# A change to a kernel

A Trainium2 kernel in Tile. Each change is traced through the code before it is run; then its result is given, and at the end why.

## The inputs

From the reference program:

~~~python
D_MODEL = 1024
BATCH = 1
SEQ = 512
DEPTH = 1
DEC_BATCH = 8
DEC_SEQ = 4
PAST_LEN = 2048
PAGE_SIZE = 128
A_HEADS = 8
A_KV = 2
A_REP = A_HEADS // A_KV
A_HD = 64
CMP_BLOCK = 32
CMP_STRIDE = 16
SEL_BLOCK = 64
TOP_N = 16
WINDOW = 512
Q_BLOCK = 128
N_BUCKETS = 32
MAX_DIST = 2048
M_HEADS = 4
M_HD = 128
M_CHUNK = 64
G_HEADS = 4
G_HD = 128
G_CHUNK = 64
CONV_W = 4
W_A = A_HEADS * A_HD
W_M = M_HEADS * M_HD
W_G = G_HEADS * G_HD
N_BRANCH = 3
EPS = 1e-6
NEG = -1e30
IN_SPLITS = (
    ('a_q', W_A),
    ('a_kv', 3 * 2 * A_KV * A_HD),
    ('a_gate', A_HEADS * 3),
    ('a_z', W_A),
    ('m_qkv', 3 * W_M),
    ('m_if', 2 * M_HEADS),
    ('m_o', W_M),
    ('m_z', W_M),
    ('g_qkv', 3 * W_G),
    ('g_ab', 2 * G_HEADS),
    ('g_z', W_G),
    ('merge', N_BRANCH * D_MODEL),
)
N_IN = sum(w for _, w in IN_SPLITS)
kernel_name = 'hybrid_nsa_mlstm_gdn_step'
~~~

The reference program's inputs, by name, type and shape:

~~~text
x_prompt: float32 [1, 512, 1024]
x_sample: float32 [8, 4, 1024]
cache_cmp_kv: float32 [1, 160, 128, 2, 2, 64]
cache_sel_kv: float32 [1, 160, 128, 2, 2, 64]
cache_win_kv: float32 [1, 8, 512, 2, 2, 64]
state_mlstm_C: float32 [1, 8, 4, 128, 128]
state_mlstm_n: float32 [1, 8, 4, 128]
state_mlstm_m: float32 [1, 8, 4]
state_gdn_S: float32 [1, 8, 4, 128, 128]
state_gdn_conv: float32 [1, 8, 3, 1536]
page_table: int32 [8, 16]
norm_g: float32 [1, 1024]
w_in: float32 [1, 1024, 9512]
a_qn: float32 [1, 64]
a_kn: float32 [1, 3, 64]
a_cmp_wk: float32 [1, 2, 32, 64, 64]
a_cmp_wv: float32 [1, 2, 32, 64, 64]
rel_bias: float32 [32, 8]
m_bi: float32 [1, 4]
m_bf: float32 [1, 4]
m_hn: float32 [1, 128]
g_conv: float32 [1, 4, 1536]
g_A_log: float32 [1, 4]
g_dt_bias: float32 [1, 4]
g_hn: float32 [1, 128]
w_branch: float32 [1, 3, 512, 1024]
w_out: float32 [1, 1024, 1024]
~~~

## The kernel

This version passes the check below. Parts that the changes do not touch are left out, as marked.

~~~python
import math
from contextlib import ExitStack, contextmanager
import numpy as np
import concourse.bass as bass
import concourse.tile as tile
from concourse import mybir
from concourse._compat import with_exitstack
F32 = mybir.dt.float32
R32 = mybir.dt.float32r
I32 = mybir.dt.int32
AF = mybir.ActivationFunctionType
ALU = mybir.AluOpType
AX = mybir.AxisListType
PSUM = bass.MemoryType.PSUM
DRAM = bass.MemoryType.DRAM
D = 1024
T = 512
NB = 8
NT = 4
NS = NB * NT
N = T + NS
HF = N // 2
QT = N // 4
# ... lines 24 to 30 left out
A2 = 4096
# ... lines 32 to 36 left out
LOW = 100000
# ... lines 38 to 46 left out
def _col_order():
# ... lines 48 to 55 left out
    cols = list(misc)
# ... lines 57 to 74 left out
def _consts():
# ... lines 76 to 95 left out
    lt = (p % 32)[:, None] < i32[None]
# ... lines 97 to 117 left out
    nm = np.zeros((128, 2, 32))
# ... lines 119 to 135 left out
    for t in range(4):
# ... lines 137 to 142 left out
        bb = _bucket(np.concatenate([dsel, dwin, dnew, dcmp]))
# ... lines 144 to 149 left out
def _layout(i):
# ... lines 151 to 155 left out
    cols = np.array(_col_order())
# ... lines 157 to 215 left out
def tile_step(ctx: ExitStack, tc: tile.TileContext, A, O):
# ... lines 217 to 221 left out
    pj = pool("pj", 2, space=PSUM)
    psa = ExitStack()
    pa, pc = [psa.enter_context(tc.tile_pool(name=n, bufs=b, space=PSUM)) for n, b in (("pa", 4), ("pc", 2))]
    dr = pool("dr", 1, space=DRAM)
    ctr = {}
    def nm(base):
        ctr[base] = ctr.get(base, 0) + 1
        return f"{base}_{ctr[base]}"
    def cpt(name, shape, dt=F32):
        return cp.tile(shape, dt, tag=name, name=name)
    arena = cpt("arena", [128, AC])
    B2, B3 = A1 + 1, A1 + A2 + 2
    tiles = [(B3, arena)]
    holes = [(B3, AC)]
    def lend(o, t, w):
        tiles.append((o, t))
        holes.insert(0, (o, w))
        holes.sort()
# ... lines 240 to 242 left out
    class Reg:
        def __init__(self, cols, end=False):
            if end:
                i = max(i for i, (o, w) in enumerate(holes) if w >= cols)
                o, w = holes[i]
                holes[i] = (o, w - cols)
                self.o, self.w, self.u = o + w - cols, cols, 0
                return
            for i, (o, w) in enumerate(holes):
                if w >= cols:
                    holes[i] = (o + cols, w - cols)
                    self.o, self.w, self.u = o, cols, 0
                    return
            raise ValueError(f"arena: {cols} columns in {holes}")
        def cols(self, a, b):
            o, t = max((x for x in tiles if x[0] <= self.o), key=lambda x: x[0])
            return t[:, self.o - o + a:self.o - o + b]
        def t(self, *shape):
            w = math.prod(shape)
            if self.u + w > self.w:
                raise ValueError(f"region of {self.w} columns: {self.u} + {w}")
            a = self.cols(self.u, self.u + w)
            self.u += w
            if len(shape) == 1:
                return a
            k = "abcd"[:len(shape)]
            return a.rearrange("p (" + " ".join(k) + ") -> p " + " ".join(k), **{c: n for c, n in zip(k, shape)})
        def ring(self, n, *shape):
            ts_ = [self.t(*shape) for _ in range(n)]
            st = [0]
            def nxt():
                st[0] += 1
                return ts_[(st[0] - 1) % n]
            return nxt
        def free(self):
            holes.append((self.o, self.w))
            holes.sort()
            out = []
            for o, w in holes:
                if out and out[-1][0] + out[-1][1] == o:
                    out[-1] = (out[-1][0], out[-1][1] + w)
                else:
                    out.append((o, w))
            holes[:] = [h for h in out if h[1]]
    def pat(shape=(128, 512)):
        return pa.tile(list(shape), F32, tag="pa", name=nm("pa"))
# ... lines 289 to 291 left out
    def C(name, *shape):
        o, w = _CI[name]
        a = cst[:, o:o + w]
        if shape:
            pat_ = "p (" + " ".join("abcd"[:len(shape)]) + ") -> p " + " ".join("abcd"[:len(shape)])
            a = a.rearrange(pat_, **{"abcd"[k]: shape[k] for k in range(len(shape))})
        return a
    ident = C('ident')
    def tr(out, in_):
        k = in_.shape[0]
        nc.tensor.transpose(out, in_, ident[:k, :k])
# ... lines 303 to 306 left out
    X = Reg(8 * N + 2 * N + N)
# ... lines 308 to 311 left out
    id32r = rp.tile([128, 32], R32, tag="id32r", name="id32r")
# ... lines 313 to 335 left out
        nc.scalar.copy(out=wh[:, :k, :], in_=wr[:, :k, :])
# ... lines 337 to 343 left out
            p = pj.tile([128, HF], F32, tag="pj", name=nm("pj"))
# ... lines 345 to 353 left out
        for _ in gemm_steps(wt, mh, ml, k, sink, rot):
# ... lines 355 to 359 left out
    def proj(j, sink):
# ... lines 361 to 371 left out
    pss = pat()
# ... lines 373 to 401 left out
    nc.scalar.copy(out=rb[:, :T], in_=pb)
# ... lines 403 to 406 left out
        nc.scalar.copy(out=xh[:, k, :], in_=xn)
# ... lines 408 to 468 left out
    def za_tile(t):
        z = yield from silu2(J_AZ + t)
        nc.gpsimd.dma_start(out=zd[0, t], in_=z)
    def zg_tile(t):
        z = yield from silu2(J_GZ + t)
        nc.gpsimd.dma_start(out=zd[2, t], in_=z)
    def zm_tile(t):
# ... lines 476 to 486 left out
    queue = []
    job = []
# ... lines 489 to 494 left out
    def fill(n):
        while n > 0 and (job or queue):
            while len(job) < AHEAD and queue:
                prime()
            try:
                n -= not next(job[0][1])
            except StopIteration:
                job.pop(0)
    @contextmanager
    def low(n=LOW):
        p = tc.cur_priority
        tc.cur_priority = p + n
        yield
        tc.cur_priority = p
# ... lines 509 to 543 left out
    nc.scalar.copy(out=cl[Lr], in_=gp[32:36, :])
# ... lines 545 to 590 left out
    gs = dr.tile([9, 4, N], F32, tag="gs", name="gs")
# ... lines 592 to 614 left out
    gpk = cpt("gpk", [128, 4, 2, 8])
    pk = pat()
    for c in range(8):
        for h2 in range(2):
            nc.tensor.matmul(pk[h2 * 64:(h2 + 1) * 64, c * 36:(c + 1) * 36], lhsT=gq[:, c * 64:(c + 1) * 64],
                             rhs=ident[:36, :36], start=True, stop=True)
    for h2 in range(2):
        hs = slice(h2 * 64, h2 * 64 + 64)
# ... lines 623 to 628 left out
    KV_ = Reg(12 * N + 2 * QT, True)
    vTt = [KV0.t(N), KV_.t(N), KV_.t(N)]
    rwr, sqr = KV_.ring(7, N), KV_.ring(3, N)
# ... lines 632 to 634 left out
    pss = pc.tile([128, 512], F32, tag="pc", name="pss")
    def sums(ps, lhsT, sq, s, first, last):
        for q in range(s.start // QT, s.stop // QT):
            nc.tensor.matmul(ps[32 * q:32 * q + 32, :QT], lhsT=lhsT, rhs=sq[:, q * QT:q * QT + QT], start=first, stop=last)
# ... lines 639 to 664 left out
    lend(0, tp.tile([128, A1], F32, tag="low", name="low"), A1)
    lps = ExitStack()
    lend(B2, lps.enter_context(tc.tile_pool(name="lp", bufs=1)).tile([128, A2], F32, tag="low2", name="low2"), A2)
    KVR, KVR2 = Reg(1024), Reg(3072)
    NA = Reg(6 * N + 2 * 5 * 128 + 128 + 32 + 128 + 512)
    kTt = [KV0.t(N), NA.t(N), NA.t(N)]
    qT = [NA.t(N) for r in range(4)]
    def rsq(ps, scale, bias, v):
        nc.vector.tensor_scalar(out=v[:, 0], in0=ps[:, :QT], scalar1=scale, scalar2=bias, op0=ALU.mult, op1=ALU.add)
        nc.scalar.activation(out=v[:, 1], in_=v[:, 0], func=AF.Sqrt)
        nc.vector.reciprocal(out=v[:, 0], in_=v[:, 1])
        for q in range(4):
            r, c = slice(32 * q, 32 * q + 32), slice(q * QT, q * QT + QT)
            nc.scalar.copy(out=hl_[r, 0, c], in_=v[r, 0])
            nc.vector.tensor_tensor(out=hl_[r, 1, c], in0=v[r, 0], in1=hl_[r, 0, c].bitcast(F32), op=ALU.subtract)
    def spread(p, lt, h):
        for k in range(2):
            nc.tensor.matmul(p[:, :HF], lhsT=lt, rhs=hl_[:, k, h * HF:h * HF + HF], start=(k == 0), stop=(k == 1))
# ... lines 683 to 687 left out
    for t in range(7):
        dst = kTt[t] if t < 3 else qT[t - 3]
# ... lines 690 to 702 left out
        nc.scalar.copy(out=vtm[b][:, :4, :], in_=p.rearrange("p (a b) -> p a b", b=128))
# ... lines 704 to 736 left out
    for src, d in ((RBt.rearrange("p b r -> p (b r)"), rb2), (V(VREL, 8), vr2)):
        nc.scalar.copy(out=d[:, 0, :], in_=src)
        nc.vector.tensor_tensor(out=d[:, 1, :], in0=src, in1=d[:, 0, :].bitcast(F32), op=ALU.subtract)
    for k in range(2):
        nc.scalar.copy(out=hl_[:32, k, :512], in_=ohp_[:32, k * 512:k * 512 + 512])
# ... lines 742 to 744 left out
        nc.scalar.copy(out=btt[:8, k, 544 - 544 * k:1056 - 544 * k], in_=p[:8, :])
# ... lines 746 to 748 left out
        nc.scalar.copy(out=hl_[:, k, :w], in_=ohs_[:, c:c + w])
# ... lines 750 to 752 left out
        nc.scalar.copy(out=bias[:, c:c + w], in_=p[:, :w])
# ... lines 754 to 769 left out
        for j, (w_, src) in enumerate(zip(wkv, (kTt[0], vTt[0]))):
# ... lines 771 to 780 left out
    nc.scalar.copy(out=kc[:, :31], in_=p[:, :31])
# ... lines 782 to 835 left out
    last_ld = [None, None, None]
    def cmp_set(S):
        acc = pc.tile([128, 512], F32, tag="pc", name=nm("cacc"))
# ... lines 839 to 915 left out
        oc = pc.tile([128, 512], F32, tag="pc", name=nm("oc"))
# ... lines 917 to 970 left out
        last_ld[2] = nc.scalar.copy(out=t, in_=p.rearrange("p (s r) -> p s r", s=4))
# ... lines 972 to 984 left out
        acc = pc.tile([128, 512], F32, tag="pc", name=nm("sacc"))
# ... lines 986 to 1033 left out
        acc = pc.tile([128, 512], F32, tag="pc", name=nm("wacc"))
# ... lines 1035 to 1059 left out
    pa, pc, pg = pool("pa2", 3, space=PSUM), pool("pc2", 1, space=PSUM), pool("pg", 2, space=PSUM)
    def pgt():
        return pg.tile([128, 512], F32, tag="pg", name=nm("pg"))
# ... lines 1063 to 1065 left out
    ks_ = ExitStack()
# ... lines 1067 to 1077 left out
    PC = Reg(2 * (512 + 32))
    PS = Reg(2 * 3 * 512)
    ptc = [None, None]
    for g in range(2):
        tcb, sc_, pc_ = PS.t(512), PS.t(512), PS.t(4, 4, 32)
# ... lines 1083 to 1108 left out
        nc.scalar.copy(out=ptc[g], in_=p)
    PS.free()
    PR = Reg(4 * 512 + 5 * 512 + 7 * 512 + 2 * 512 + 8 * 8)
# ... lines 1112 to 1118 left out
    def att(r, trp):
        acc = pc.tile([128, 512], F32, tag="pc", name=nm("pacc"))
# ... lines 1121 to 1127 left out
        for i in range(4):
# ... lines 1129 to 1131 left out
            for b in (1, 2):
                ps = [pat() for g in range(2)]
# ... lines 1134 to 1162 left out
        nc.scalar.copy(out=ost, in_=acc)
# ... lines 1164 to 1178 left out
    ML_ = Reg(1536 + 512 + 2 * 512 + 4 * 132 + 512 + 2 * 4 * 132 + 512 + 16 * 4, True)
# ... lines 1180 to 1182 left out
    kwr, hmr, csr = ML_.ring(1, 4, 128), ML_.ring(1, 4, 128), ML_.ring(2, 4, 132)
    dn, rec, ssq, rst = [ML_.t(16) for _ in range(4)]
    bc1 = lambda a, P_: a.rearrange("(o h) t -> o h t", o=1).to_broadcast([P_, 4, a.shape[-1]])
    nc.sync.dma_start(out=qts, in_=bc1(gs[2][:, T:], 128))
# ... lines 1187 to 1191 left out
    for c in range(4):
        cs = slice(c * 128, c * 128 + 128)
# ... lines 1194 to 1196 left out
        nc.sync.dma_start(out=mb, in_=bc1(gs[1][:, cs], 128))
        if c:
            qt = qtr()
            nc.sync.dma_start(out=qt, in_=bc1(gs[2][:, cs], 128))
            for h in range(4):
                nc.gpsimd.tensor_tensor(out=qt[:, h, :], in0=qt[:, h, :], in1=mc[:, h, :], op=ALU.mult)
        p = pgt()
        for h in range(4):
            nc.tensor.matmul(p[:, h * 128:h * 128 + 128], lhsT=mc[:, 4 + h, :], rhs=mc[:, h, :], start=True, stop=True)
        for h in range(4):
            nc.vector.scalar_tensor_tensor(out=e[:, h, :], in0=mb[:, h, :], scalar=gtm[:, c, h:1 + h], in1=C('mtri'),
                                           op0=ALU.subtract, op1=ALU.max)
        nc.scalar.activation(out=e, in_=e, func=AF.Exp, scale=-1.0)
        nc.vector.tensor_tensor(out=e, in0=e, in1=p.rearrange("p (h t) -> p h t", h=4), op=ALU.mult)
        p = pgt()
        for h in range(4):
            tr(p[:, h * 128:h * 128 + 128], mc[:, 4 + h, :])
        nc.vector.tensor_tensor(out=kw, in0=p.rearrange("p (h d) -> p h d", h=4),
                                in1=gtm[:, c, 16:20].unsqueeze(2).to_broadcast([128, 4, 128]), op=ALU.mult)
        p = pgt()
        for h in range(4):
            tr(p[:, h * 128:h * 128 + 128], mc[:, 8 + h, :])
        nc.scalar.copy(out=va[:, :, :128], in_=p.rearrange("p (h d) -> p h d", h=4))
        for h0 in (0, 2):
            p = pgt()
            pv_ = p[:, :258].rearrange("p (h e) -> p h e", h=2)
            for h in (h0, h0 + 1):
                nc.tensor.matmul(pv_[:, h - h0, :], lhsT=e[:, h, :], rhs=va[:, h, :129], start=True, stop=(c == 0))
                if c:
                    nc.tensor.matmul(pv_[:, h - h0, :], lhsT=qt[:, h, :], rhs=Cp[:, h, :129], start=False, stop=True)
            i = c * 4 + h0
            nc.scalar.activation(out=dn[:, i:i + 2].unsqueeze(2), in_=pv_[:, :, 128:129], func=AF.Abs)
            nc.vector.tensor_tensor(out=dn[:, i:i + 2], in0=dn[:, i:i + 2], in1=gtm[:, c, 12 + h0:14 + h0], op=ALU.max)
            nc.vector.reciprocal(out=rec[:, i:i + 2], in_=dn[:, i:i + 2])
            nc.vector.tensor_tensor(out=hm[:, h0:h0 + 2, :], in0=pv_[:, :, :128],
                                    in1=rec[:, i:i + 2].unsqueeze(2).to_broadcast([128, 2, 128]), op=ALU.mult)
        Cn = csr()
        for h0 in (0, 2):
            p = pgt()
            pv_ = p[:, :258].rearrange("p (h e) -> p h e", h=2)
            for h in (h0, h0 + 1):
                nc.tensor.matmul(pv_[:, h - h0, :], lhsT=kw[:, h, :], rhs=va[:, h, :129], start=True, stop=True)
            if c == 0:
                nc.scalar.copy(out=Cn[:, h0:h0 + 2, :129], in_=pv_)
            else:
                for h in (h0, h0 + 1):
                    nc.vector.scalar_tensor_tensor(out=Cn[:, h, :129], in0=Cp[:, h, :129], scalar=bcol[:, 0, h, c:c + 1],
                                                   in1=pv_[:, h - h0, :], op0=ALU.mult, op1=ALU.add)
        Cp = Cn
        i4 = slice(c * 4, c * 4 + 4)
        head_norm(hm, 128, 4, ssq[:, i4], rst[:, i4], e)
        p = pgt()
        for h in range(4):
            tr(p[:, h * 128:h * 128 + 128], hm[:, h, :])
        nc.scalar.copy(out=kw, in_=p.rearrange("p (h t) -> p h t", h=4))
        nc.scalar.dma_start(out=od[1, :, :, cs].rearrange("h p n -> p h n"), in_=kw)
    nc.sync.dma_start(out=O['mCp'].rearrange("h d e -> d h e"), in_=Cp[:, :, :128])
    mnp = cpt("mnp", [128, 4])
    nc.gpsimd.tensor_copy(out=mnp.unsqueeze(2), in_=Cp[:, :, 128:129])
    nc.sync.dma_start(out=O['mnp'], in_=mnp)
    ML_.free()
    HB = NB // 2
    MS = Reg(HB * 4 * 132 + 1056 + HB * 129 + 132 + 3 * 128 + 32 * 3 + 64 + 8, True)
# ... lines 1260 to 1264 left out
    for h in range(4):
        nc.sync.dma_start(out=e_s[Hq(h)], in_=gs[1, h:h + 1, T:].to_broadcast([32, 32]))
    nc.vector.tensor_scalar(out=e_s, in0=e_s, scalar1=gS_[:, 0:1], scalar2=None, op0=ALU.subtract)
    nc.vector.tensor_tensor(out=e_s, in0=e_s, in1=C('stri'), op=ALU.max)
    nc.scalar.activation(out=e_s, in_=e_s, func=AF.Exp, scale=-1.0)
# ... lines 1270 to 1273 left out
    p = pgt()
# ... lines 1275 to 1277 left out
    p = pgt()
    for i, m in enumerate((mk_, mv_)):
# ... lines 1280 to 1283 left out
    nc.scalar.copy(out=vas[:, :128], in_=p[:, 128:256])
    po = pgt()
    for b0 in (0, HB):
# ... lines 1287 to 1294 left out
        nc.vector.tensor_tensor(out=vm, in0=vas[:, :129].unsqueeze(1).to_broadcast([128, HB, 129]),
                                in1=C('bsel')[:, b0:b0 + HB].unsqueeze(2).to_broadcast([128, HB, 129]), op=ALU.mult)
        for b in range(0, HB, 2):
            for h in range(4):
                p = pgt()
                nc.tensor.matmul(p[:, :258], lhsT=kws[Hq(h)], rhs=vm[Hq(h), b:b + 2, :].rearrange("p b e -> p (b e)"), start=True, stop=True)
                s4 = Cs[:, b:b + 2, h, :129]
                nc.gpsimd.tensor_tensor(out=s4, in0=s4, in1=bcol[:, 0, h, 4 + b0 + b:6 + b0 + b].unsqueeze(2).to_broadcast([128, 2, 129]), op=ALU.mult)
                nc.vector.tensor_tensor(out=s4, in0=s4, in1=p[:, :258].rearrange("p (b e) -> p b e", b=2), op=ALU.add)
        nc.scalar.dma_start(out=O['mCs'][b0:b0 + HB].rearrange("b h d e -> d (b h) e"),
# ... lines 1305 to 1308 left out
    nc.scalar.activation(out=s8[:, 0:1], in_=po[:, 128:129], func=AF.Abs)
    nc.vector.tensor_tensor(out=s8[:, 0:1], in0=s8[:, 0:1], in1=gS_[:, 3:4], op=ALU.max)
    nc.vector.reciprocal(out=s8[:, 1:2], in_=s8[:, 0:1])
    nc.vector.tensor_scalar(out=h_s, in0=po[:, :128], scalar1=s8[:, 1:2], scalar2=None, op0=ALU.mult)
    head_norm(h_s.unsqueeze(1), 128, 1, s8[:, 2:3], s8[:, 3:4], sq_s.unsqueeze(1))
    p = pgt()
    tr(p[:, :128], h_s)
    nc.scalar.copy(out=h_s, in_=p[:, :128])
    nc.scalar.dma_start(out=od[1, :, :, T:].rearrange("h p n -> p h n"), in_=h_s.rearrange("p (h t) -> p h t", h=4))
    nc.sync.dma_start(out=O['mns'], in_=n1)
    MS.free()
    MLq.free()
# ... lines 1321 to 1326 stand in the diff
    thr, zr, tpr = TP.ring(1, N), TP.ring(2, N), TP.ring(1, N)
    KQ = gqt[:, :4096].rearrange("p (a c q h i) -> p a c q h i", a=2, c=8, q=2, h=2)
    KQh = lambda h, q: KQ[:, h // 2, :, q, h % 2, :]
    KQs = gqt[:, 4096:].rearrange("p (h i) -> p h i", h=4)
    gvT = GV.t(4, N)
    gvf = gvT.rearrange("p h n -> p (h n)")
    gvp = gvf[:, :2048].rearrange("p (a c h i) -> p a c h i", a=2, c=8, h=2)
    gvs = gvf[:, 2048:].rearrange("p (h n) -> p h n", h=4)
    rawr, cvr = CV.ring(2, 572), CV.ring(3, 572)
    gst, gco, gcs_ = CV.t(12, NB, 3), CV.t(12, 3), CV.t(12, NB, 3)
    nc.scalar.dma_start(out=gst, in_=A['gcv'])
    cvw = V(VCONV, 48).rearrange("p (t j) -> p t j", j=4)
    def g_tile(t):
# ... lines 1340 to 1344 left out
        def sink(s, p):
            if s.start == 0:
                nc.scalar.copy(out=rw[:, 3:3 + HF], in_=p)
            else:
                nc.scalar.copy(out=rw[:, 3 + HF:515], in_=p[:, :T - HF])
                nc.vector.tensor_copy(out=rs[:, :, 3:7], in_=p[:, T - HF:].rearrange("p (b x) -> p b x", x=4))
        yield from proj_steps(J_G + t, sink)
        nc.gpsimd.tensor_copy(out=gco[:, t], in_=rw[:, 512:515])
        nc.gpsimd.tensor_copy(out=gcs_[:, t], in_=rs[:, :, 4:7])
        cv = cvr()
        nc.scalar.activation(out=cv[:, :568], in_=rw[:, :568], func=AF.Copy, scale=cvw[:, t, 0:1])
        for j in range(1, 4):
            nc.vector.scalar_tensor_tensor(out=cv[:, :568], in0=rw[:, j:j + 568], scalar=cvw[:, t, j:j + 1], in1=cv[:, :568],
                                           op0=ALU.mult, op1=ALU.add)
        th = cvr()
        nc.scalar.activation(out=th[:, :568], in_=cv[:, :568], func=AF.Tanh, scale=0.5)
        h = t % 4
        if t < 8:
            o = 64 * (t < 4)
            dp, dsm = KQh(h, int(t < 4)), KQs[:, h, o // 2:o // 2 + 32]
        else:
            dp, dsm = gvp[:, h // 2, :, h % 2, :], gvs[:, h]
        sm_ = lambda x: x[:, 515:571].rearrange("p (b x) -> p b x", x=7)[:, :, :4]
        nc.vector.scalar_tensor_tensor(out=dp, in0=th[:, :T].rearrange("p (c i) -> p c i", i=64), scalar=1.0,
# ... lines 1369 to 1412 stand in the diff
    SG = Reg(4096 + 1024 + 9 * 128 + 64 * 2 + 16)
    Sg = SG.t(NB, 4, 128)
    kM = [KM.t(4 * 256 + 32) for _ in range(2)]
    vm = SG.t(NB, 128)
    v_s, k_s, r_s, br, xs, o_s, sq_s, D_s, A_s = [SG.t(128) for _ in range(9)]
    ng_s, sc8 = SG.t(32), SG.t(8)
    for b in range(0, NB, 2):
        nc.sync.dma_start(out=Sg[:, b:b + 2].rearrange("p b h e -> p (b h) e"),
                          in_=A['gS'][b:b + 2].rearrange("b h d e -> d (b h) e"))
    for h in range(4):
        nc.sync.dma_start(out=ng_s[32 * h:32 * h + 32, :], in_=gs[5, h:h + 1, T:].to_broadcast([32, 32]))
    for q in range(2):
        nc.gpsimd.memset(kM[q], 0.0)
        for h in range(4):
            nc.gpsimd.tensor_copy(out=kM[q][:, h * 256:h * 256 + 288].rearrange("p (b x) -> p b x", x=36)[:, :, :4],
                                  in_=KQs[:, h, q * 32:q * 32 + 32].rearrange("p (b t) -> p b t", t=4))
    Dt, aTs, At = D_s[:, :32], D_s[:, 32:64], A_s[:, :32]
    nc.vector.tensor_scalar(out=Dt, in0=ng_s, scalar1=gS_[:, 5:6], scalar2=None, op0=ALU.subtract)
    nc.vector.tensor_tensor(out=Dt, in0=Dt, in1=C('stri'), op=ALU.max)
    nc.scalar.activation(out=Dt, in_=Dt, func=AF.Exp, scale=-1.0)
    p = pgt()
    for h in range(4):
        nc.tensor.matmul(p[Hq(h), :64], lhsT=KQs[:, h, 0:32], rhs=KQs[:, h, :], start=True, stop=True)
    nc.vector.tensor_tensor(out=At, in0=p[:, :32], in1=Dt, op=ALU.mult)
    nc.vector.tensor_tensor(out=At, in0=At, in1=C('sstrict'), op=ALU.mult)
    nc.vector.tensor_tensor(out=aTs, in0=p[:, 32:64], in1=Dt, op=ALU.mult)
    p = pgt()
    for h in range(4):
        nc.tensor.matmul(p[Hq(h), :128], lhsT=gvs[:, h], rhs=ident, start=True, stop=True)
    for h in range(4):
        nc.tensor.matmul(p[Hq(h), 128:256], lhsT=KQs[:, h, 0:32], rhs=ident, start=True, stop=True)
    nc.scalar.mul(out=v_s, in_=p[:, :128], mul=0.5)
    nc.vector.tensor_scalar(out=k_s, in0=p[:, 128:256], scalar1=gS_[:, 7:8], scalar2=None, op0=ALU.mult)
    p = pgt()
# ... lines 1447 to 1459 left out
    for it in range(3):
        p = pgt()
# ... lines 1462 to 1465 left out
    p = pgt()
# ... lines 1467 to 1470 left out
    p = pgt()
    tr(p[:, :128], o_s)
    nc.vector.tensor_copy(out=ogs, in_=p[:, :128].rearrange("p (h t) -> p h t", h=4))
    nc.vector.tensor_tensor(out=vm, in0=xs.unsqueeze(1).to_broadcast([128, NB, 128]),
                            in1=C('bsel').unsqueeze(2).to_broadcast([128, NB, 128]), op=ALU.mult)
    for b4 in range(0, NB, 4):
        for h in range(4):
            p = pgt()
            nc.tensor.matmul(p, lhsT=k_s[Hq(h)], rhs=vm[Hq(h), b4:b4 + 4, :].rearrange("p b e -> p (b e)"), start=True, stop=True)
            s4 = Sg[:, b4:b4 + 4, h, :]
            nc.gpsimd.tensor_tensor(out=s4, in0=s4, in1=bcol[:, 1, h, 8 + b4:12 + b4].unsqueeze(2).to_broadcast([128, 4, 128]), op=ALU.mult)
            nc.vector.tensor_tensor(out=s4, in0=s4, in1=p.rearrange("p (b e) -> p b e", b=4), op=ALU.add)
        nc.sync.dma_start(out=O['gSs'][b4:b4 + 4].rearrange("b h d e -> d (b h) e"),
# ... lines 1484 to 1507 stand in the diff
        z = gzr()
# ... lines 1509 to 1628 stand in the diff
        Sn = Sr()
        for hp in range(2):
            for h2 in range(2):
                nc.tensor.matmul(pS[h2][:, hp * 128:hp * 128 + 128], lhsT=kpk[H2(h2), hp, c, :], rhs=vn[H2(h2), hp, :], start=True, stop=True)
        for hp in range(2):
            for h2 in range(2):
                h = hp * 2 + h2
                if c == 0:
                    nc.vector.tensor_copy(out=Sn[:, h, :], in_=pS[h2][:, hp * 128:hp * 128 + 128])
                else:
# ... lines 1639 to 1653 stand in the diff
                i4 = slice((c // 4 * 2 + hp) * 4, (c // 4 * 2 + hp) * 4 + 4)
                head_norm(o_[:, hp, c4:c + 1, :], 128, 4, ssq[:, i4], rst[:, i4], vpk[:, hp, c4:c + 1, :])
                p = pat()
                for k in range(4):
                    tr(p[:, k * 128:k * 128 + 128], o_[:, hp, c4 + k, :])
                for h2 in range(2):
                    z = gvT[:, hp * 2 + h2, c4 * 64:c4 * 64 + 256]
                    nc.vector.scalar_tensor_tensor(
# ... lines 1662 to 1667 stand in the diff
    TP.u = 0
    tmr, mzr, mor = TM.ring(3, N), TP.ring(2, N), TP.ring(2, N)
    oh_, ol_ = [None], [None]
    def put(c, s, src, e=nc.gpsimd):
        nc.scalar.copy(out=oh_[0][:, c, s], in_=src)
        e.tensor_tensor(out=ol_[0][:, c, s], in0=src, in1=oh_[0][:, c, s].bitcast(F32), op=ALU.subtract)
    def merge(i, first):
        for j in range(8):
            tm = tmr()
            nc.sync.dma_start(out=tm, in_=mgd[i * 8 + j])
            def sink(s, p):
# ... lines 1679 to 1685 left out
    MPR.free()
    for i, sc_ in ((0, 0.5), (1, hns[:, 1:2])):
        oh_[0], ol_[0] = xh[:, 4 * i:4 * i + 4, :], xl[:, 4 * i:4 * i + 4, :]
        for t in range(4):
            if i == 0:
                z = gaT[t]
            else:
# ... lines 1693 to 1695 left out
                nc.vector.scalar_tensor_tensor(out=z, in0=z, scalar=sc_, in1=o, op0=ALU.mult, op1=ALU.mult)
            put(t, slice(0, N), z, nc.vector if t % 2 == i else nc.gpsimd)
        merge(i, i == 0)
        if i == 0:
            for s in (slice(0, 256), slice(256, 512), slice(512, N)):
# ... lines 1701 to 1704 left out
    XR = Reg(3 * N)
    xrr = XR.ring(3, N)
    for j in range(8):
        k = (j + 4) % 8
        nc.scalar.mul(out=xh[:, k, :], in_=yacc[:, j, :], mul=0.5)
        nc.vector.scalar_tensor_tensor(out=xl[:, k, :], in0=yacc[:, j, :], scalar=0.5, in1=xh[:, k, :].bitcast(F32),
                                       op0=ALU.mult, op1=ALU.subtract)
    for j in range(8):
        xr = xrr()
        nc.sync.dma_start(out=xr, in_=A['xT'][:, j, :])
        def sink(s, p):
            nc.vector.tensor_tensor(out=xr[:, s], in0=xr[:, s], in1=p, op=ALU.add)
            if j == 7:
                nc.sync.dma_start(out=O['yT'][j][:, s], in_=xr[:, s])
# ... lines 1719 to 1721 left out
        else:
            ps = [pj.tile([128, HF], F32, tag="pj", name=nm("pj")) for h in range(2)]
            ops = [(w[i > 1], (xh, xl, xh)[i], c) for c in range(8) for i in range(3)]
            for i, (wt, m, c) in enumerate(ops):
                for h in range(2):
                    nc.tensor.matmul(ps[h], lhsT=wt[:, c, :], rhs=m[:, (c + 4) % 8, h * HF:h * HF + HF], start=(i == 0), stop=(i == 23))
            for h in range(2):
                sink(slice(h * HF, h * HF + HF), ps[h])
        if j < 7:
            nc.sync.dma_start(out=O['yT'][j], in_=xr)
def _kernel(inputs):
# ... lines 1733 to 1736 left out
    A, O, arrays = {}, {}, {}
    for n, a in arr.items():
        arrays[f"in_{n}_dram"] = a
        A[n] = nc.dram_tensor(f"in_{n}_dram", a.shape, mybir.dt.from_np(a.dtype), kind="ExternalInput").ap()
    for n, s in _OUTS:
        O[n] = nc.dram_tensor(f"out_{n}_dram", s, F32, kind="ExternalOutput").ap()
    with tile.TileContext(nc, schedule_with_timeline_sim=True) as tc:
        tile_step(tc, A, O)
    r = _run(nc, [arrays], core_ids=[0]).results[0]
    return _collect({n: r[f"out_{n}_dram"] for n, _ in _OUTS})
def _collect(r):
# ... lines 1748 to 1757 left out
    out += [r['gcp'].transpose(2, 1, 0).reshape(1, 1, 3, 1536), r['gcs'].transpose(2, 3, 1, 0).reshape(1, NB, 3, 1536)]
# ... lines 1759 to 1761 left out
~~~

## The check

Each version is built for the chip and then run in the instruction-level simulator with its race detector on. The run must end, and the outputs must be finite and agree with the reference within bounds. A version can fail by a data race, a semaphore race, a deadlock, NaN or inf, wrong values, a read of memory that it has not written, or a refusal by the build. The simulator fills memory that was never written with NaN and refuses most reads of bytes that still belong to an earlier tile. Tile gives a tile its slot at its first write; tiles of one tag take their slots in the order in which the code first writes them, while other ready work may be reordered; a deadlock over slots is found when the kernel is built. The race detector takes semaphore waits and drains, with what follows from them, as order. Queue order serves between TensorE's matmuls and transposes, except in the row-tile case below; on another engine it does not order a compute instruction's write after an earlier compute instruction's read, whatever the distance. It also counts as data races, when nothing orders them, two engines on one PSUM bank and 32-partition quadrant, reads included; two matmuls from different row tiles of one tiling mode into one bank and quadrant; and two Pool instructions in which different Q7 cores both read or both write the same 16 partitions, the cores being counted from each operand's start partition. A wait on an engine's compute instruction covers its earlier compute instructions. Most reads of SBUF or PSUM bytes last written under another tensor's name are refused, padding included.

## Change 1, to the kernel above

~~~diff
--- before.py
+++ after.py
@@ -1321,6 +1321,20 @@
     for r in range(ATTN, 4):
         att(r, pgt)
     nc.gpsimd.memset(hl_.bitcast(F32), 0.0)
+    ks_.close()
+    PR.free()
+    PC.free()
+    NA.free()
+    lend(B2, pool("lp2", 1).tile([128, A2], F32, tag="low3", name="low3"), A2)
+    W1 = Reg(2048)
+    ZB = Reg(4 * 256)
+    W2, W3 = Reg(2 * 1024), Reg(4 * 1024)
+    Dm = W1.t(2, 8, 64)
+    Bp, aT = [W2.t(2, 8, 64) for _ in range(2)]
+    T3, T4, T5, bb = [W3.t(2, 8, 64) for _ in range(4)]
+    Zb, Zy, Zp, Yc = [ZB.t(16, 16) for _ in range(4)]
+    flat = lambda a: a.rearrange("p h c i -> p (h c) i")
+    H2 = lambda h2: slice(h2 * 64, h2 * 64 + 64)
     CV = Reg(2 * 572 + 3 * 572 + 288 + 36 + 288)
     GV = Reg(4 * N, True)
     TP = Reg(4 * N, True)
@@ -1369,44 +1383,150 @@
                                        in1=cv[:, :T].rearrange("p (c i) -> p c i", i=64), op0=ALU.add, op1=ALU.mult)
         nc.vector.scalar_tensor_tensor(out=dsm.rearrange("p (b x) -> p b x", x=4), in0=sm_(th), scalar=1.0, in1=sm_(cv),
                                        op0=ALU.add, op1=ALU.mult)
-    queue[:0] = [('g-proj', g_tile, t) for t in range(12)]
-    with tc.issue_after(last_ld[2].ins):
+    def g_tiles(ts):
+        queue[:0] = [('g-proj', g_tile, t) for t in ts]
         while any(q[0] == 'g-proj' for q in queue + job):
             fill(1)
-    nc.sync.dma_start(out=O['gcp'], in_=gco)
-    nc.sync.dma_start(out=O['gcs'], in_=gcs_)
-    CV.free()
     LG = Reg(2 * N + 2 * QT)
-    sqr = LG.ring(2, N)
-    pss = pj.tile([128, HF], F32, tag="pj", name=nm("pj"))
-    for t in range(8):
-        h, o, sq = t % 4, 64 * (t < 4), sqr()
-        s4 = sq.rearrange("p (q x) -> p q x", q=4)
-        nc.scalar.activation(out=s4[:, :, :128].rearrange("p q (c i) -> p q c i", c=2),
-                             in_=KQh(h, o // 64).rearrange("p (q c) i -> p q c i", q=4), func=AF.Square)
-        nc.scalar.activation(out=s4[:, :, 128:], in_=KQs[:, h, o // 2:o // 2 + 32].rearrange("p (q x) -> p q x", q=4), func=AF.Square)
-        sums(pss, C('gsum')[:, 8 - t:40 - t], sq, slice(0, N), t == 0, t == 7)
-    rsq(pss, C('gsc'), C('gbi'), LG.t(2, QT))
-    for t in range(8):
-        h, o = t % 4, 64 * (t < 4)
-        lt = id32r[:, t:t + 1].to_broadcast([128, 128])
-        for q in (0, 2):
-            p = pat()
-            spread(p, lt, q // 2)
-            p = p[:, :2 * QT].rearrange("p (q x) -> p q x", q=2)
-            dp = KQh(h, o // 64)[:, 2 * q:2 * q + 4].rearrange("p (q c) i -> p q c i", q=2)
-            nc.vector.tensor_tensor(out=dp, in0=dp, in1=p[:, :, :128].rearrange("p q (c i) -> p q c i", c=2), op=ALU.mult)
-            dsm = KQs[:, h, o // 2 + 8 * q:o // 2 + 8 * q + 16].rearrange("p (q x) -> p q x", q=2)
-            nc.vector.tensor_tensor(out=dsm, in0=dsm, in1=p[:, :, 128:], op=ALU.mult)
-    LG.free()
-    ks_.close()
-    PR.free()
-    PC.free()
-    NA.free()
-    lend(B2, pool("lp2", 1).tile([128, A2], F32, tag="low3", name="low3"), A2)
+    sqr, lgg = LG.ring(2, N), LG.t(2, QT)
+    def g_norm(ts):
+        pss = pj.tile([128, HF], F32, tag="pj", name=nm("pj"))
+        for t in ts:
+            h, o, sq = t % 4, 64 * (t < 4), sqr()
+            s4 = sq.rearrange("p (q x) -> p q x", q=4)
+            nc.scalar.activation(out=s4[:, :, :128].rearrange("p q (c i) -> p q c i", c=2),
+                                 in_=KQh(h, o // 64).rearrange("p (q c) i -> p q c i", q=4), func=AF.Square)
+            nc.scalar.activation(out=s4[:, :, 128:], in_=KQs[:, h, o // 2:o // 2 + 32].rearrange("p (q x) -> p q x", q=4), func=AF.Square)
+            sums(pss, C('gsum')[:, 8 - t:40 - t], sq, slice(0, N), t == ts[0], t == ts[-1])
+        rsq(pss, C('gsc'), C('gbi'), lgg)
+        for t in ts:
+            h, o = t % 4, 64 * (t < 4)
+            lt = id32r[:, t:t + 1].to_broadcast([128, 128])
+            for q in (0, 2):
+                p = pat()
+                spread(p, lt, q // 2)
+                p = p[:, :2 * QT].rearrange("p (q x) -> p q x", q=2)
+                dp = KQh(h, o // 64)[:, 2 * q:2 * q + 4].rearrange("p (q c) i -> p q c i", q=2)
+                nc.vector.tensor_tensor(out=dp, in0=dp, in1=p[:, :, :128].rearrange("p q (c i) -> p q c i", c=2), op=ALU.mult)
+                dsm = KQs[:, h, o // 2 + 8 * q:o // 2 + 8 * q + 16].rearrange("p (q x) -> p q x", q=2)
+                nc.vector.tensor_tensor(out=dsm, in0=dsm, in1=p[:, :, 128:], op=ALU.mult)
     hns = cpt("hns", [128, 2])
     nc.vector.tensor_scalar(out=hns[:, 0:1], in0=V(VGHN), scalar1=0.5, scalar2=None, op0=ALU.mult)
     nc.vector.tensor_scalar(out=hns[:, 1:2], in0=V(VMHN), scalar1=0.25, scalar2=None, op0=ALU.mult)
+    with tc.issue_after(last_ld[2].ins):
+        g_tiles(range(4, 8))
+    g_norm(range(4, 8))
+    for h2 in range(2):
+        hs = slice(h2 * 64, h2 * 64 + 64)
+        for dst, q in ((Dm, 5), (bb, 8)):
+            src = gs[q].rearrange("(o a b) t -> o a b t", o=1, b=2)[:, :, h2, :T]
+            nc.sync.dma_start(out=dst[hs].rearrange("p h c i -> p h (c i)"), in_=src.to_broadcast([64, 2, T]))
+    gb = lambda q: gpk[:, q].rearrange("p h c -> p (h c)").unsqueeze(2)
+    nc.vector.tensor_tensor(out=flat(Dm), in0=flat(Dm), in1=gb(0).to_broadcast([128, 16, 64]), op=ALU.subtract)
+    nc.vector.tensor_tensor(out=flat(Dm), in0=flat(Dm), in1=C('gtri').unsqueeze(1).to_broadcast([128, 16, 64]), op=ALU.max)
+    nc.scalar.activation(out=Dm, in_=Dm, func=AF.Exp, scale=-1.0)
+    Db = T3
+    nc.vector.tensor_tensor(out=flat(Db), in0=flat(Dm), in1=gb(3).to_broadcast([128, 16, 64]), op=ALU.mult)
+    def k_by(q, ev):
+        for hp in range(2):
+            p = pat()
+            pv_ = p.rearrange("p (c i) -> p c i", c=8)
+            for c in range(8):
+                for h2 in range(2):
+                    nc.tensor.matmul(pv_[H2(h2), c, :], lhsT=KQ[:, hp, c, 0, h2, :], rhs=KQ[:, hp, c, q, h2, :], start=True, stop=True)
+            ev(hp, pv_)
+    k_by(0, lambda hp, p: nc.vector.tensor_tensor(out=Bp[:, hp], in0=p, in1=Db[:, hp], op=ALU.mult))
+    bd = dr.tile([128, 16, 64], F32, tag="bd", name="bd")
+    bd2 = dr.tile([128, 16, 16], F32, tag="bd2", name="bd2")
+    nc.sync.dma_start(out=bd, in_=flat(Bp))
+    for k in range(8):
+        nc.sync.dma_start(out=Zb[k * 16:k * 16 + 16],
+                          in_=bd[k * 16:k * 16 + 16, :, (k % 4) * 16:(k % 4) * 16 + 16].rearrange("j k i -> k j i"))
+    zf = lambda a: a.rearrange("p a b -> p (a b)")
+    nc.vector.tensor_scalar(out=zf(Zb), in0=zf(Zb), scalar1=-1.0, scalar2=None, op0=ALU.mult)
+    nc.gpsimd.memset(zf(Zy), 0.0)
+    for z_ in (Zb, Zy):
+        nc.vector.memset(zf(z_)[:, 0:256:17], 1.0)
+    for j in range(14, -1, -1):
+        m = 16 - j
+        pr_ = zf(Zp)[:, :m * m].rearrange("p (i k) -> p i k", k=m)
+        nc.vector.tensor_tensor(out=pr_, in0=Zb[:, j, j:].unsqueeze(1).to_broadcast([128, m, m]),
+                                in1=Zy[:, j:, j:].rearrange("p k i -> p i k"), op=ALU.mult)
+        nc.vector.tensor_reduce(out=Zy[:, j, j:], in_=pr_, axis=AX.X, op=ALU.add)
+    for k in range(8):
+        nc.sync.dma_start(out=bd2[k * 16:k * 16 + 16].rearrange("j k i -> k j i"), in_=Zy[k * 16:k * 16 + 16])
+    nc.sync.dma_start(out=Yc, in_=bd2)
+    Y = T3
+    nc.vector.tensor_tensor(out=flat(Y).rearrange("p k (q i) -> p k q i", q=4),
+                            in0=Yc.unsqueeze(2).to_broadcast([128, 16, 4, 16]),
+                            in1=C('blk16').rearrange("p (o q u) -> p o q u", o=1, u=1).to_broadcast([128, 16, 4, 16]), op=ALU.mult)
+    def diag(lhs, rhs, ev):
+        for hp in range(2):
+            p = pat()
+            pv_ = p.rearrange("p (c i) -> p c i", c=8)
+            for c in range(8):
+                for h2 in range(2):
+                    nc.tensor.matmul(pv_[H2(h2), c, :], lhsT=lhs[H2(h2), hp, c, :],
+                                     rhs=rhs[H2(h2)] if len(rhs.shape) == 2 else rhs[H2(h2), hp, c, :],
+                                     start=True, stop=True)
+            ev(hp, pv_)
+    YT, (P1, Bm) = W1.t(2, 8, 64), (T4, T5)
+    diag(Y, C('id64'), lambda hp, p: nc.scalar.copy(out=YT[:, hp], in_=p))
+    for lev, msk in enumerate(('off16', 'off32')):
+        nc.gpsimd.tensor_tensor(out=flat(Bm), in0=flat(Bp), in1=C(msk).unsqueeze(1).to_broadcast([128, 16, 64]), op=ALU.mult)
+        diag(Bm, YT, lambda hp, p: nc.scalar.copy(out=P1[:, hp], in_=p))
+        if lev == 0:
+            diag(Y, P1, lambda hp, p: nc.vector.tensor_tensor(out=YT[:, hp], in0=YT[:, hp], in1=p, op=ALU.add))
+        diag(P1, Y, lambda hp, p: nc.vector.tensor_tensor(out=Y[:, hp], in0=Y[:, hp], in1=p, op=ALU.add))
+    nc.vector.tensor_tensor(out=flat(Y), in0=flat(Y), in1=flat(bb), op=ALU.mult)
+    g_tiles((0, 1, 2, 3, 8, 9, 10, 11))
+    nc.sync.dma_start(out=O['gcp'], in_=gco)
+    nc.sync.dma_start(out=O['gcs'], in_=gcs_)
+    g_norm(range(4))
+    LG.free()
+    CV.free()
+    queue += [('z-a', za_tile, t) for t in range(4)] + [('z-g', zg_tile, t) for t in range(4)]
+    queue += [('z-m', zm_tile, t) for t in range(4)]
+    with low():
+        fill(9999)
+    k_by(1, lambda hp, p: nc.vector.tensor_tensor(out=aT[:, hp], in0=p, in1=Dm[:, hp], op=ALU.mult))
+    ZB.free()
+    VP = Reg(2048 * 2 + 1024 + 512 + 64)
+    vpk, kpk = VP.t(2, 8, 128), VP.t(2, 8, 128)
+    Sr, vnr = VP.ring(2, 4, 128), VP.ring(2, 2, 128)
+    neG, rst, ssq = VP.t(2, 8), VP.t(16), VP.t(16)
+    EG = Reg(1024)
+    eg = EG.t(2, 8, 64)
+    for hp in range(2):
+        nc.sync.dma_start(out=eg.rearrange("p h c i -> p h (c i)"),
+                          in_=gs[6, 2 * hp:2 * hp + 2, :T].rearrange("(o h) t -> o h t", o=1).to_broadcast([128, 2, T]))
+        for h2 in range(2):
+            nc.gpsimd.tensor_tensor(out=KQ[:, hp, :, 1, h2, :], in0=KQ[:, hp, :, 1, h2, :], in1=eg[:, h2], op=ALU.mult)
+    EG.free()
+    nc.vector.tensor_scalar(out=neG, in0=gpk[:, 1], scalar1=-1.0, scalar2=None, op0=ALU.mult)
+    kne = W3.cols(1024, 3 * 1024).rearrange("p (h c e) -> p h c e", h=2, c=8)
+    for src in (None, KQ):
+        for hp in range(2):
+            for c4 in range(0, 8, 4):
+                p = pat()
+                pv_ = p.rearrange("p (c x) -> p c x", c=4)
+                for c in range(4):
+                    lt = gvp[:, hp, c4 + c] if src is None else KQ[:, hp, c4 + c, 0]
+                    tr(pv_[:, c, :], lt.rearrange("p h i -> p (h i)"))
+                if src is None:
+                    nc.scalar.mul(out=vpk[:, hp, c4:c4 + 4, :], in_=pv_, mul=0.5)
+                else:
+                    for dst, sc_ in ((kne, neG[:, hp, c4:c4 + 4]), (kpk, gpk[:, 2, hp, c4:c4 + 4])):
+                        nc.vector.tensor_tensor(out=dst[:, hp, c4:c4 + 4, :], in0=pv_,
+                                                in1=sc_.unsqueeze(2).to_broadcast([128, 4, 128]), op=ALU.mult)
+    nW = [a.rearrange("p (c h i) -> p c h i", c=8, h=2) for a in (W2.cols(0, 1024), W1.cols(1024, 2048))]
+    for hp in range(2):
+        ps = [pgt() for _ in range(2)]
+        for c in range(8):
+            for h2 in range(2):
+                nc.tensor.matmul(ps[h2][:, c * 64:c * 64 + 64], lhsT=kne[H2(h2), hp, c, :], rhs=Y[H2(h2), hp, c, :], start=True, stop=True)
+        for h2 in range(2):
+            nc.scalar.copy(out=nW[hp][:, :, h2, :], in_=ps[h2].rearrange("p (c i) -> p c i", c=8))
     OG = Reg(4 * NS)
     ogs = OG.t(4, NS)
     KM = Reg(2 * (1024 + 32))
@@ -1484,24 +1604,9 @@
                           in_=Sg[:, b4:b4 + 4].rearrange("p b h e -> p (b h) e"))
     SG.free()
     KM.free()
-    queue += [('z-a', za_tile, t) for t in range(4)] + [('z-g', zg_tile, t) for t in range(4)]
-    queue += [('z-m', zm_tile, t) for t in range(4)]
-    with low():
-        fill(6 * len(queue) + 24 + 6 * len(job))
     YA = Reg(8 * N, True)
     yacc = YA.t(8, N)
     TM = Reg(3 * N, True)
-    W1 = Reg(1024)
-    ZB = Reg(4 * 256)
-    W2, W3 = Reg(2 * 1024), Reg(4 * 1024)
-    Dm = W1.t(2, 8, 64)
-    Bp, aT = [W2.t(2, 8, 64) for _ in range(2)]
-    T3, T4, T5, bb = [W3.t(2, 8, 64) for _ in range(4)]
-    VP = Reg(2048 * 2 + 1024 + 1024 + 64)
-    vpk, kpk = VP.t(2, 8, 128), VP.t(2, 8, 128)
-    Sr = VP.ring(2, 4, 128)
-    rr, vnr = VP.ring(2, 2, 128), VP.ring(2, 2, 128)
-    neG, rst = VP.t(2, 8), VP.t(16)
     GA, GZ = Reg(4 * N), Reg(N)
     gaT, gzr = [GA.t(N) for _ in range(4)], GZ.ring(1, N)
     for t in range(4):
@@ -1509,120 +1614,29 @@
         nc.sync.dma_start(out=z, in_=zd[0, t])
         nc.sync.dma_start(out=gaT[t], in_=od[0, t])
         nc.vector.scalar_tensor_tensor(out=gaT[t], in0=gaT[t], scalar=0.5, in1=z, op0=ALU.mult, op1=ALU.mult)
-    Zb, Zy, Zp, Yc = [ZB.t(16, 16) for _ in range(4)]
-    flat = lambda a: a.rearrange("p h c i -> p (h c) i")
-    for h2 in range(2):
-        hs = slice(h2 * 64, h2 * 64 + 64)
-        for dst, q in ((Dm, 5), (bb, 8)):
-            src = gs[q].rearrange("(o a b) t -> o a b t", o=1, b=2)[:, :, h2, :T]
-            nc.sync.dma_start(out=dst[hs].rearrange("p h c i -> p h (c i)"), in_=src.to_broadcast([64, 2, T]))
-    gb = lambda q: gpk[:, q].rearrange("p h c -> p (h c)").unsqueeze(2)
-    nc.vector.tensor_tensor(out=flat(Dm), in0=flat(Dm), in1=gb(0).to_broadcast([128, 16, 64]), op=ALU.subtract)
-    nc.vector.tensor_tensor(out=flat(Dm), in0=flat(Dm), in1=C('gtri').unsqueeze(1).to_broadcast([128, 16, 64]), op=ALU.max)
-    nc.scalar.activation(out=Dm, in_=Dm, func=AF.Exp, scale=-1.0)
-    Db = T3
-    nc.vector.tensor_tensor(out=flat(Db), in0=flat(Dm), in1=gb(3).to_broadcast([128, 16, 64]), op=ALU.mult)
-    nc.vector.tensor_scalar(out=neG, in0=gpk[:, 1], scalar1=-1.0, scalar2=None, op0=ALU.mult)
-    H2 = lambda h2: slice(h2 * 64, h2 * 64 + 64)
-    for hp in range(2):
-        for c4 in range(0, 8, 4):
-            p = pat()
-            pv_ = p.rearrange("p (c x) -> p c x", c=4)
-            for c in range(4):
-                for h2 in range(2):
-                    h = hp * 2 + h2
-                    nc.tensor.matmul(pv_[H2(h2), c, :].rearrange("p (q i) -> p q i", q=2), lhsT=KQ[:, hp, c4 + c, 0, h2, :],
-                                     rhs=KQ[:, hp, c4 + c, :, h2, :], start=True, stop=True)
-            nc.vector.tensor_tensor(out=Bp[:, hp, c4:c4 + 4, :], in0=pv_[:, :, :64], in1=Db[:, hp, c4:c4 + 4, :], op=ALU.mult)
-            nc.vector.tensor_tensor(out=aT[:, hp, c4:c4 + 4, :], in0=pv_[:, :, 64:], in1=Dm[:, hp, c4:c4 + 4, :], op=ALU.mult)
-    for src, dst, sc_ in ((None, vpk, 0), (KQ, kpk, 1)):
-        for hp in range(2):
-            for c4 in range(0, 8, 4):
-                p = pat()
-                pv_ = p.rearrange("p (c x) -> p c x", c=4)
-                for c in range(4):
-                    lt = gvp[:, hp, c4 + c] if src is None else KQ[:, hp, c4 + c, 0]
-                    tr(pv_[:, c, :], lt.rearrange("p h i -> p (h i)"))
-                if src is None:
-                    nc.scalar.mul(out=dst[:, hp, c4:c4 + 4, :], in_=pv_, mul=0.5)
-                else:
-                    nc.vector.tensor_tensor(out=dst[:, hp, c4:c4 + 4, :], in0=pv_,
-                                            in1=gpk[:, 2, hp, c4:c4 + 4].unsqueeze(2).to_broadcast([128, 4, 128]), op=ALU.mult)
     nc.sync.dma_start(out=gvT, in_=zd[2].rearrange("t p n -> p t n"))
     nc.vector.scalar_tensor_tensor(out=gvT[:, :, T:], in0=gvT[:, :, T:], scalar=hns[:, 0:1], in1=ogs, op0=ALU.mult, op1=ALU.mult)
-    bd = dr.tile([128, 16, 64], F32, tag="bd", name="bd")
-    bd2 = dr.tile([128, 16, 16], F32, tag="bd2", name="bd2")
-    nc.sync.dma_start(out=bd, in_=flat(Bp))
-    for k in range(8):
-        nc.sync.dma_start(out=Zb[k * 16:k * 16 + 16],
-                          in_=bd[k * 16:k * 16 + 16, :, (k % 4) * 16:(k % 4) * 16 + 16].rearrange("j k i -> k j i"))
-    zf = lambda a: a.rearrange("p a b -> p (a b)")
-    nc.vector.tensor_scalar(out=zf(Zb), in0=zf(Zb), scalar1=-1.0, scalar2=None, op0=ALU.mult)
-    nc.gpsimd.memset(zf(Zy), 0.0)
-    for z_ in (Zb, Zy):
-        nc.vector.memset(zf(z_)[:, 0:256:17], 1.0)
-    for j in range(14, -1, -1):
-        m = 16 - j
-        pr_ = zf(Zp)[:, :m * m].rearrange("p (i k) -> p i k", k=m)
-        nc.vector.tensor_tensor(out=pr_, in0=Zb[:, j, j:].unsqueeze(1).to_broadcast([128, m, m]),
-                                in1=Zy[:, j:, j:].rearrange("p k i -> p i k"), op=ALU.mult)
-        nc.vector.tensor_reduce(out=Zy[:, j, j:], in_=pr_, axis=AX.X, op=ALU.add)
-    for k in range(8):
-        nc.sync.dma_start(out=bd2[k * 16:k * 16 + 16].rearrange("j k i -> k j i"), in_=Zy[k * 16:k * 16 + 16])
-    nc.sync.dma_start(out=Yc, in_=bd2)
-    Y = T3
-    nc.vector.tensor_tensor(out=flat(Y).rearrange("p k (q i) -> p k q i", q=4),
-                            in0=Yc.unsqueeze(2).to_broadcast([128, 16, 4, 16]),
-                            in1=C('blk16').rearrange("p (o q u) -> p o q u", o=1, u=1).to_broadcast([128, 16, 4, 16]), op=ALU.mult)
-    def diag(lhs, rhs, ev):
-        for hp in range(2):
-            p = pat()
-            pv_ = p.rearrange("p (c i) -> p c i", c=8)
-            for c in range(8):
-                for h2 in range(2):
-                    nc.tensor.matmul(pv_[H2(h2), c, :], lhsT=lhs[H2(h2), hp, c, :],
-                                     rhs=rhs[H2(h2)] if len(rhs.shape) == 2 else rhs[H2(h2), hp, c, :],
-                                     start=True, stop=True)
-            ev(hp, pv_)
-    YT = Dm
-    P1, Bm = T4, T5
-    diag(Y, C('id64'), lambda hp, p: nc.scalar.copy(out=YT[:, hp], in_=p))
-    for lev, msk in enumerate(('off16', 'off32')):
-        nc.gpsimd.tensor_tensor(out=flat(Bm), in0=flat(Bp), in1=C(msk).unsqueeze(1).to_broadcast([128, 16, 64]), op=ALU.mult)
-        diag(Bm, YT, lambda hp, p: nc.scalar.copy(out=P1[:, hp], in_=p))
-        if lev == 0:
-            diag(Y, P1, lambda hp, p: nc.vector.tensor_tensor(out=YT[:, hp], in0=YT[:, hp], in1=p, op=ALU.add))
-        diag(P1, Y, lambda hp, p: nc.vector.tensor_tensor(out=Y[:, hp], in0=Y[:, hp], in1=p, op=ALU.add))
-    nc.vector.tensor_tensor(out=flat(Y), in0=flat(Y), in1=flat(bb), op=ALU.mult)
-    with low():
-        fill(9999)
-    ZB.free()
-    W1.free()
-    o_ = W3.cols(1024, 3 * 1024).rearrange("p (h c e) -> p h c e", h=2, c=8)
+    o_ = kne
     S_ = None
-    ssq = VP.t(16)
-    for c in range(8):
-        r = rr()
-        if c == 0:
-            rsrc = [vpk[:, hp, 0, :] for hp in range(2)]
-        else:
-            pA = pat()
-            pv_ = pA.rearrange("p (q h e) -> p q h e", q=2, h=2)
-            for q in range(2):
-                for hp in range(2):
-                    for h2 in range(2):
-                        nc.tensor.matmul(pv_[H2(h2), q, hp, :], lhsT=KQ[:, hp, c, q, h2, :],
-                                         rhs=S_[:, hp * 2 + h2, :], start=True, stop=True)
-            for hp in range(2):
-                nc.vector.scalar_tensor_tensor(out=r[:, hp, :], in0=pv_[:, 0, hp, :], scalar=neG[:, hp, c:c + 1],
-                                               in1=vpk[:, hp, c, :], op0=ALU.mult, op1=ALU.add)
-            for hp in range(2):
-                nc.vector.tensor_scalar(out=o_[:, hp, c, :], in0=pv_[:, 1, hp, :], scalar1=gpk[:, 1, hp, c:c + 1], scalar2=None, op0=ALU.mult)
-            rsrc = [r[:, hp, :] for hp in range(2)]
-        pB = pat()
+    def solved(c):
+        p = pat()
         for hp in range(2):
             for h2 in range(2):
-                nc.tensor.matmul(pB[H2(h2), hp * 128:hp * 128 + 128], lhsT=Y[H2(h2), hp, c, :], rhs=rsrc[hp][H2(h2)], start=True, stop=True)
+                nc.tensor.matmul(p[H2(h2), hp * 128:hp * 128 + 128], lhsT=Y[H2(h2), hp, c, :], rhs=vpk[H2(h2), hp, c, :],
+                                 start=(hp == 0), stop=(c == 0 and hp == 1))
+        return p
+    pB = solved(0)
+    for c in range(8):
+        pO = pc.tile([128, 512], F32, tag="pc", name=nm("pO"))
+        if c:
+            for hp in range(2):
+                for h2 in range(2):
+                    nc.tensor.matmul(pB[H2(h2), hp * 128:hp * 128 + 128], lhsT=nW[hp][:, c, h2, :], rhs=S_[:, hp * 2 + h2, :],
+                                     start=False, stop=(hp == 1))
+            for hp in range(2):
+                for h2 in range(2):
+                    nc.tensor.matmul(pO[H2(h2), hp * 128:hp * 128 + 128], lhsT=KQ[:, hp, c, 1, h2, :], rhs=S_[:, hp * 2 + h2, :],
+                                     start=(hp == 0), stop=False)
         vn = vnr()
         nc.scalar.copy(out=vn, in_=pB[:, :256].rearrange("p (h e) -> p h e", h=2))
         pS = [pgt() for _ in range(2)]
@@ -1639,15 +1653,13 @@
                     nc.vector.scalar_tensor_tensor(out=Sn[:, h, :], in0=S_[:, h, :], scalar=bcol[:, 1, h, c:c + 1],
                                                    in1=pS[h2][:, hp * 128:hp * 128 + 128], op0=ALU.mult, op1=ALU.add)
         S_ = Sn
-        pO = pat()
         for hp in range(2):
             for h2 in range(2):
-                nc.tensor.matmul(pO[H2(h2), hp * 128:hp * 128 + 128], lhsT=aT[H2(h2), hp, c, :], rhs=vn[H2(h2), hp, :], start=True, stop=True)
-        pv_ = pO[:, :256].rearrange("p (h e) -> p h e", h=2)
-        if c == 0:
-            nc.scalar.copy(out=o_[:, :, c, :], in_=pv_)
-        else:
-            nc.vector.tensor_tensor(out=o_[:, :, c, :], in0=o_[:, :, c, :], in1=pv_, op=ALU.add)
+                nc.tensor.matmul(pO[H2(h2), hp * 128:hp * 128 + 128], lhsT=aT[H2(h2), hp, c, :], rhs=vn[H2(h2), hp, :],
+                                 start=(c == 0 and hp == 0), stop=(hp == 1))
+        if c < 7:
+            pB = solved(c + 1)
+        nc.scalar.copy(out=o_[:, :, c, :], in_=pO[:, :256].rearrange("p (h e) -> p h e", h=2))
         if c % 4 == 3:
             c4 = c - 3
             for hp in range(2):
@@ -1662,6 +1674,7 @@
                         out=z.rearrange("p (c i) -> p c i", c=4), in0=z.rearrange("p (c i) -> p c i", c=4), scalar=hns[:, 0:1],
                         in1=p.rearrange("p (c h i) -> p c h i", c=4, h=2)[:, :, h2, :], op0=ALU.mult, op1=ALU.mult)
     nc.sync.dma_start(out=O['gSp'].rearrange("h d e -> d h e"), in_=S_)
+    W1.free()
     VP.free()
     W2.free()
     W3.free()
~~~

### Trace

1. The diff in its order.
 - After `att`: `ks_.close()`, the frees of PR, PC and NA and the `low3` lend move up. W1 (now 2048), ZB, W2 and W3 are allocated there.
 - `g_tiles(ts)` and `g_norm(ts)` replace the single 12-tile pass and the 8-tile norm. They touch queue/job, pj, pa, `hl_` and LG.
 - k tiles 4..7 go first. Dm, Db, `k_by(0)`, Zb/Zy/Yc, Y and YT follow; then the other g tiles, the z fill and `k_by(1)`.
 - VP shrinks. EG scales q by `gs[6]`. `kne` and `nW` are new, on old bytes of W3, W2 and W1.
 - After the samples the old Dm/Bp/Y block is removed.
 - The chunk loop: `rr` and `pA` go, `solved(c)` is new, pB and pO accumulate, and pO moves to tag "pc".
 - `W1.free()` moves to the end.

2. Tile split. For t in 4..7, `int(t < 4)` is 0 and `o` is 0, so these tiles write `KQh(h, 0)` and columns 0:32 of KQs. `k_by(0)` reads `KQ[:, hp, c, 0, h2, :]` on both sides, which is q=0 only. It follows `g_norm(range(4, 8))`, so every byte is written and normalised. `k_by(1)` reads q=1 after `g_norm(range(4))`. The v tiles 8..11 are also in the second call, ahead of the transposes of `gvp`. `O['gcp']` and `O['gcs']` leave after all twelve. This closes.

3. `g_norm` on half the tiles. In the first call, `C('gsum')[:, 8 - t:40 - t]` moves a marked column so that tile t lands in row t of each 32-row group. Rows 0..3 then hold zero sums. Does 1/sqrt make inf there, and 0·inf a NaN in `spread`? Rows 8..31 had zero sums before and entered the same matmul, so for those `gbi` must be nonzero. The values of `gbi` in rows 0..3 are left out; they carry the epsilon of the q norm. A nonzero epsilon gives a finite value, which the one-hot `id32r[:, t:t+1]` drops. `start` is `t == ts[0]` (4, then 0) and `stop` is 7, then 3. The second call rewrites the same diagonal blocks of `hl_`, and the memset zeros elsewhere remain. `lgg` is rewritten whole by `rsq`. This closes except for that unseen constant.

4. Lifetimes in W1, W2 and W3.
 - Dm is W1[0:1024], YT is W1[1024:2048]. Dm now survives to `k_by(1)`, as needed, because YT no longer shares it.
 - Db = T3 is read by `k_by(0)` before Y overwrites T3.
 - `W3.cols(1024, 3 * 1024)` is 2048 columns = T4 and T5, that is P1 and Bm, both dead after the last `diag`. bb at 3072 is not touched, and Y at 0 is not touched.
 - `W2.cols(0, 1024)` is Bp, last read for Bm. aT is W2[1024:2048] and is kept. `W1.cols(1024, 2048)` is YT, dead.
 - `o_ = kne`: kne is last read by the nW matmuls, before the first write of o_ at c=0.
 All are slices of tracked tiles, so the write-after-read edges are Tile's. Does ZB die before another region takes its place? Yc is consumed in Y before `ZB.free()`.

5. VP: 2048·2 for vpk and kpk, `Sr` 2·512 = 1024, `vnr` 2·256 = 512, then 16+16+16 = 48 of 64. It fits. Later `head_norm` writes scratch into `vpk[:, hp, c4:c + 1, :]`. `solved(c + 1)` is issued before it and reads chunk c+1, outside c4..c. At c=3 the scratch is chunks 0..3 and `solved(4)` reads 4. No conflict.

6. Algebra. Before: vn = Yᵀ(vpk + neG·(k S)). Now: `nW[d, i]` = Σj kne[j,d]·Y[j,i], with lhsT [64,128] and rhs [64,64], out [128,64]. pB = Yᵀ vpk + nWᵀ S, lhsT [128,64], rhs [128,128]. This is equal, since kne = kᵀ·neG. For o: before, (q·S)·gpk[:,1] + aTᵀ vn. Now q is multiplied by `gs[6]`. Dm pairs `gs[5]` with gpk 0, and `bb` pairs `gs[8]` with gpk 3, so gpk 1 pairs with `gs[6]`; the fill of gpk is left out. The scaling comes after `k_by(1)` in the code, so aT sees unscaled q. The loop scales KQ only, so KQs for the samples stays unscaled.

7. EG legality. `gs[6, 2*hp:2*hp+2, :T]` becomes [1,2,512], broadcast to [128,2,512]; eg is [128,2,512] flat. The GpSimd product has [128,8,64] operands, all in SBUF and starting at partition 0, so cores own the same partitions in each. For hp=1 the DMA overwrites eg after hp=0's reads, a tracked edge.

8. Accumulation in pB. At c=0, `start=(hp == 0)`: h2=0 writes partitions 0..63, h2=1 writes 64..127. By the Trainium skill's PSUM page, a first matmul clears the bits of the whole bank only on the quadrants it writes, and a later one without the flag overwrites where the bit is clear. So hp=1 at columns 128:256 overwrites onto clear bits. For c=1 and c=7 the nW matmuls come with `start=False` onto set bits and add. pO at c>0: the KQ matmuls start at hp=0, hp=1 overwrites, and aT adds. At c=0 no KQ matmul exists, and aT carries `start=(c == 0 and hp == 0)`. No second start falls inside a live group in the same quadrants.

9. Row tiles. `solved` uses K=64 at rows 0 or 64; nW uses K=128 at row 0, into the same bank and quadrants. Is that two row tiles of one mode? The contraction heights are 64 and 128, so the modes differ. The check names different row tiles of one tiling mode. Within one mode, h2=0 and h2=1 go to different quadrants in pB and pO, and to different banks in `ps` and `pS`. Closed by the stated rule.

10. Slots. pa2 has 3, pc2 1, pg 2, pj 2: 8 banks, unchanged. pB(c+1) takes one pa slot; in the code it comes after the copy of pB(c) into vn. At c=3 two further `pat()` tiles come after pB(4), and each is read before a later one needs its slot. pO(c+1) waits for the copy of pO(c), which depends on earlier matmuls only. `nW` takes both pg slots and releases them by the ACT copies. No circular wait appears. The fill in `low()` runs all z jobs, as `fill(9999)` did; zd is read after it in the code.

11. Arena. AC and A1 are left out, so the true total cannot be formed. Compare peaks in columns. Old, at GA/GZ: 4352+1632+1024+1024+2048+4096+6208+2720+4352+128 = 27584. New at SG: 2048+2048+4096+5696+128+2112+6416+4352 = 26896. New at GA/GZ: 4352+1632+8192+5696+2720+4352+128 = 27072. Both are below the old peak; fragmentation across the three tiles remains unproved, as `YA` needs 4352 in one hole.

12. Names. `rst`, `ssq`, `Y`, `aT` now live across the sample block. Its printed lines rebind `vm`, `p`, `s4` and none of these; the rest is left out. gvT is refilled from `zd[2]` only after `gvp` is transposed and `gvs` read.

13. No fault follows from the printed lines. The riskiest new access is the mixed accumulation into pB, closed by `start=(hp == 0)` with disjoint quadrants for h2. What remains possible is an arena hole too small at the build or an unseen constant. The forecast is a pass.

Verdict before the run: it passes the check (chance of passing: 77 in 100).

### Result

The version passed the check. It also gave the right result on a Trainium2 chip.

## Why change 1 passed

A near version produced NaN or inf:

~~~text
NonfiniteError: zd_271 has 69632 nan elements, 100%
~~~

From that version to this one:

~~~diff
--- before.py
+++ after.py
@@ -1489,5 +1489,5 @@
     queue += [('z-m', zm_tile, t) for t in range(4)]
     with low():
-        fill(6 * len(queue) + 24 + 6 * len(job))
+        fill(9999)
     k_by(1, lambda hp, p: nc.vector.tensor_tensor(out=aT[:, hp], in0=p, in1=Dm[:, hp], op=ALU.mult))
     ZB.free()
~~~

The place most easily broken is the draining of the z jobs. `za_tile` and `zg_tile` write `zd[0, t]` and `zd[2, t]`; `zm_tile` is left out, but takes its place in the same queue. These generators run only inside `fill`. The removed block held a second `with low(): fill(9999)`, ahead of the chunk loop. In the passing kernel before the change, that call finished what the bounded fill left over.

The change deletes it and keeps one call, and that call is `fill(9999)`. It traces the remaining z jobs to the end before any printed read of `zd`.

The near version had `fill(6 * len(queue) + 24 + 6 * len(job))` there. Twelve queued jobs make that 96 plus 6 per open job, and no printed fill follows. Its message reports 69632 NaN, 100%: 128 × 544, one whole z tile never written. Jobs run in queue order, and the old kernel read `zd[0, t]` and `zd[2]` after the same bounded fill and passed. So the tile is likely one of z-m's, read at a left-out line; the message names only `zd_271`.

The deciding rule comes from the code and the message: a generator not run to its end emits none of its remaining instructions, and the simulator fills memory that was never written with NaN.

The trace in hindsight. Step 10 decided it: "The fill in `low()` runs all z jobs", with `zd` read after it. It gave this one line and did not ask what a bounded count would leave over once the second fill was gone. The column sums 27584, 26896 and 27072 recount, as do the 1024, 512 and 48 of VP and the 8 banks. Steps 3, 6, 11 and 12 rested on left-out lines. The pass settles their doubts: `gbi` gives finite values in rows 0..3, `gs[6]` matches gpk 1, the arena has room, and no left-out sample line spoils a name still needed.

To carry over. When a change removes the last call that drains a queue of generators, check that the remaining call runs them all before the first read of what they write, rather than a counted number of steps.
